# Rescheduling of the Strassen units: early joining of the shared banks, evenly spread S steps, reordered conv gate and z units, and a half-by-half final norm

A Trainium2 kernel in Tile, reviewed for correctness before it was run.

## The reference

~~~python
import jax, jax.numpy as jnp
from jax import lax
import numpy as np
D_MODEL = 4096
BATCH = 1
SEQ = 256
DEPTH = 1
N_BRANCHES = 2
POOL_WIDTH = D_MODEL // 2
CONV_WIDTH = D_MODEL // 2
POOL_WINDOWS = (2, 4, 8, 16)
N_POOL_GROUPS = len(POOL_WINDOWS)
POOL_GROUP_DIM = POOL_WIDTH // N_POOL_GROUPS
CONV_K = 3
NORM_EPS = 1e-6
SPLIT_SIZES = (POOL_WIDTH, POOL_WIDTH, CONV_WIDTH, CONV_WIDTH, CONV_WIDTH, CONV_WIDTH,
               N_BRANCHES * D_MODEL)
PROJ_WIDTH = sum(SPLIT_SIZES)
SPLIT_POINTS = tuple(int(v) for v in np.cumsum(SPLIT_SIZES)[:-1])
kernel_name = "hybrid_pool_shortconv_gated_merge"
def rmsnorm(x, w):
    xf = x.astype(jnp.float32)
    y = xf * lax.rsqrt(jnp.mean(xf * xf, axis=-1, keepdims=True) + NORM_EPS)
    return (y * w.astype(jnp.float32)).astype(x.dtype)
def causal_multiscale_pool(u, pool_w, pool_scale):
    b, s, _ = u.shape
    ug = u.reshape(b, s, N_POOL_GROUPS, POOL_GROUP_DIM).astype(jnp.float32)
    cs = lax.cumsum(ug, axis=1)
    cs_pad = jnp.concatenate([jnp.zeros((b, 1, N_POOL_GROUPS, POOL_GROUP_DIM), jnp.float32), cs], axis=1)
    t1 = jnp.arange(1, s + 1, dtype=jnp.float32)
    pooled = []
    for g, w in enumerate(POOL_WINDOWS):
        upper = cs_pad[:, 1:, g]
        lower = jnp.concatenate([jnp.zeros((b, w - 1, POOL_GROUP_DIM), jnp.float32),
                                 cs_pad[:, : s + 1 - w, g]], axis=1)
        count = jnp.minimum(t1, jnp.float32(w))[None, :, None]
        pooled.append((upper - lower) / count - ug[:, :, g])
    pooled = jnp.stack(pooled, axis=2).astype(u.dtype)
    mixed = jnp.einsum('bsgc,gcd->bsgd', pooled, pool_w)
    return mixed.reshape(b, s, POOL_WIDTH) * pool_scale
def causal_gated_shortconv(u, b_gate, c_gate, conv_w, conv_b):
    s = u.shape[1]
    v = c_gate * u
    vpad = jnp.pad(v, ((0, 0), (CONV_K - 1, 0), (0, 0)))
    y = conv_b + sum(conv_w[k] * vpad[:, k:k + s] for k in range(CONV_K))
    return b_gate * y
def setup_inputs(seed: int = 0) -> dict:
    key = jax.random.key(seed)
    ks = jax.random.split(key, 11)
    d = D_MODEL
    x = jax.random.normal(ks[0], (BATCH, SEQ, d), jnp.float32)
    norm_w = 1.0 + 0.02 * jax.random.normal(ks[1], (DEPTH, d), jnp.float32)
    w_in = jax.random.normal(ks[2], (DEPTH, d, PROJ_WIDTH), jnp.float32) * d ** -0.5
    pool_w = jax.random.normal(ks[3], (DEPTH, N_POOL_GROUPS, POOL_GROUP_DIM, POOL_GROUP_DIM), jnp.float32) * POOL_GROUP_DIM ** -0.5
    pool_scale = 1.0 + 0.1 * jax.random.normal(ks[4], (DEPTH, POOL_WIDTH), jnp.float32)
    conv_w = jax.random.normal(ks[5], (DEPTH, CONV_K, CONV_WIDTH), jnp.float32) * CONV_K ** -0.5
    conv_b = 0.02 * jax.random.normal(ks[6], (DEPTH, CONV_WIDTH), jnp.float32)
    gate_b = 0.02 * jax.random.normal(ks[7], (DEPTH, N_BRANCHES, d), jnp.float32)
    w_branch = jax.random.normal(ks[8], (DEPTH, N_BRANCHES, POOL_WIDTH, d), jnp.float32) * POOL_WIDTH ** -0.5
    w_out = jax.random.normal(ks[9], (DEPTH, d, d), jnp.float32) * d ** -0.5
    final_norm_w = 1.0 + 0.02 * jax.random.normal(ks[10], (d,), jnp.float32)
    return {"x": x, "norm_w": norm_w, "w_in": w_in, "pool_w": pool_w,
            "pool_scale": pool_scale, "conv_w": conv_w, "conv_b": conv_b,
            "gate_b": gate_b, "w_branch": w_branch, "w_out": w_out,
            "final_norm_w": final_norm_w}
def reference(x, norm_w, w_in, pool_w, pool_scale, conv_w, conv_b, gate_b, w_branch, w_out, final_norm_w):
    b, s, d = x.shape
    for l in range(DEPTH):
        h = rmsnorm(x, norm_w[l])
        proj = jnp.einsum('bsd,de->bse', h, w_in[l])
        u_p, z_p, u_c, b_c, c_c, z_c, g_logit = jnp.split(proj, SPLIT_POINTS, axis=-1)
        y_pool = causal_multiscale_pool(u_p, pool_w[l], pool_scale[l]) * jax.nn.silu(z_p)
        y_conv = causal_gated_shortconv(u_c, b_c, c_c, conv_w[l], conv_b[l]) * jax.nn.silu(z_c)
        ys = jnp.stack([y_pool, y_conv], axis=2)
        br = jnp.einsum('bsnc,ncd->bsnd', ys, w_branch[l])
        gates = jax.nn.sigmoid(g_logit.reshape(b, s, N_BRANCHES, d) + gate_b[l])
        merged = jnp.sum(gates * br, axis=2)
        x = x + jnp.einsum('bsd,de->bse', merged, w_out[l])
    return rmsnorm(x, final_norm_w)
_drawn_inputs = setup_inputs
def setup_inputs(seed=0):
    import zlib
    import numpy as np
    out = dict(_drawn_inputs(seed))
    spreads = {}
    factors = {'norm_w': 3.857, 'conv_b': 40.237, 'gate_b': 8.0, 'final_norm_w': 8.125, 'pool_scale': 8.0}
    for name, (base, spread) in spreads.items():
        noise = np.random.default_rng([zlib.crc32(name.encode()), seed]).standard_normal(out[name].shape)
        drawn = base * np.exp(spread * noise) if base else spread * noise
        out[name] = __import__('jax').numpy.asarray(drawn.astype(out[name].dtype))
    for name, factor in factors.items():
        out[name] = (out[name] * factor).astype(out[name].dtype)
    return out
~~~

## The kernel before

This version passed the check below.

Parts that the change does not touch are left out, as marked.

~~~python
from collections import deque
from contextlib import ExitStack
import concourse.bass as bass
import concourse.tile as tile
from concourse import mybir
from concourse.masks import make_identity
from concourse._compat import with_exitstack
F32 = mybir.dt.float32
F32R = mybir.dt.float32r
BF16 = mybir.dt.bfloat16
AF = mybir.ActivationFunctionType
ALU = mybir.AluOpType
P = 128
T = 256
D = 4096
HALF = D // 2
NU = 1024
NH = 512
EPS = 1e-6
WINDOWS = (2, 4, 8, 16)
KB = 256
NP_X, NS_X = 10, 6
NP_Y, NS_Y = 6, 2
RING = 60
NRAW = 3
AHEAD = 3
TICK = 6
WARM = 10
TAIL = 3
@with_exitstack
def hybrid_block(ctx: ExitStack, tc: tile.TileContext, x, norm_w, w_in, pool_w, pool_scale,
# ... lines 32 to 35 left out
    pin = tc.keep_in_program_order
    def act(dst, src, func=AF.Copy, **kw):
        return pin(nc.scalar.activation(dst, src, func, **kw))
    def tt(dst, a, b, op):
        return pin(nc.vector.tensor_tensor(out=dst, in0=a, in1=b, op=op))
    def mul(dst, a, b):
        return tt(dst, a, b, ALU.mult)
    def add(dst, a, b):
        return tt(dst, a, b, ALU.add)
    def sub(dst, a, b):
        return tt(dst, a, b, ALU.subtract)
    def stt(dst, a, s, b, op0, op1, **kw):
        return pin(nc.vector.scalar_tensor_tensor(out=dst, in0=a, scalar=s, in1=b, op0=op0, op1=op1, **kw))
    def load(dst, src):
        return pin(nc.sync.dma_start(dst, src))
    def move(dst, src):
        return pin(nc.gpsimd.dma_start(dst, src))
    const = ctx.enter_context(tc.tile_pool(name="const", bufs=1))
    PSUM = bass.MemoryType.PSUM
    psum = ctx.enter_context(tc.tile_pool(name="psum", bufs=1, space=PSUM))
    dram = ctx.enter_context(tc.tile_pool(name="dram", bufs=1, space=bass.MemoryType.DRAM))
    def sb(name, shape, dt=F32):
        return const.tile(shape, dt, name=name)
    arena = sb("arena", [P, (4 * NP_X + 7 * NS_X) * KB], F32R)
    ring = sb("ring", [P, RING * KB], F32R)
    raw = sb("raw", [P, NRAW, 2 * NU])
    R = sb("R", [P, 2, NU])
    E = sb("E", [P, 2, NU])
    Y = sb("Y", [P, 2, NU])
    V = sb("V", [P, 2, NH])
    sa = sb("sa", [P, 8, P])
    ident = sb("ident", [P, P])
    par_n = sb("par_n", [P, 32])
    par = sb("par", [P, 64])
    rin = sb("rin", [P, 2])
    rout = sb("rout", [P, 2])
    ssq = sb("ssq", [P, 2, 8])
    ossq = sb("ossq", [P, 2, 4])
    PE = [psum.tile([P, 2, NH], F32, name=f"sums{t}") for t in range(2)]
    PF = [psum.tile([P, NH], F32, name=f"shared{i}") for i in range(4)]
    gates_d = dram.tile([2, 4, P, 2, NU], F32, name="gates_d")
    y_d = dram.tile([2, 2, P, 4, 2, T], F32, name="y_d")
    m_d = dram.tile([4, P, 4, 2, T], F32, name="m_d")
    o_d = dram.tile([3, P, 2, NU], F32, name="o_d")
    xrows = xf.rearrange("(t p) d -> p t d", p=P)
    xhome = (R, E, Y, R)
    def xs(a, b, t=None):
        q = xhome[a // NU]
        s = slice(a % NU, (b - 1) % NU + 1)
        return q[:, :, s] if t is None else q[:, t, s]
    def load_x(a, b, queue=None):
        pin((queue or nc.sync).dma_start(xs(a, b), xrows[:, :, a:b]))
    opening = ExitStack()
    ctx.enter_context(opening)
    op = opening.enter_context(tc.tile_pool(name="opening", bufs=1))
# ... lines 91 to 95 left out
    def s_slot(i):
        o = 4 * KB * NP_X + 7 * KB * i
        return arena[:, o:o + 7 * KB].rearrange("p (a o c) -> p a o c", a=2, o=7)
    def sp_slot(i):
        o = 4 * KB * NP_X + 7 * KB * i
        return arena[:, o:o + 4 * KB].rearrange("p (a k t c) -> p a k t c", a=2, k=2, t=2)
    Q3, Q5, Q6, Q7, A12, A22, A11, A21 = range(8)
    class Operand:
        def __init__(self, kind, view, region):
            self.kind, self.view, self.region = kind, view, region
            self.ready = False
    busy = {}
    class Ring:
# ... lines 109 to 129 left out
    class Step:
        def __init__(self, unit, kind, src=None, op=None, **kw):
            self.unit, self.kind, self.src, self.op = unit, kind, src, op
            self.__dict__.update(kw)
            self.raw = None
            self.pre = []
        def micros(self):
# ... lines 137 to 151 left out
            if self.kind == "S":
                q = r.rearrange("p (i n) -> p i n", i=4)
                tv = V
                def sums(_):
                    add(tv, q[:, 0:1].to_broadcast([P, 2, NH]), q[:, 1:3])
                def direct(block):
# ... lines 158 to 185 left out
            if self.kind == "M":
# ... lines 187 to 189 left out
                def weights(block):
# ... lines 191 to 194 left out
                    act(self.h, q)
                    sub(self.l, q, self.h.bitcast(F32))
                def pooled(block):
                    self.ba = block
                    self.ah = piece(block, 0, 4).rearrange("p (k t) -> p k t", k=4)
                    self.al = piece(block, 4, 4).rearrange("p (k t) -> p k t", k=4)
                    act(self.ah, e)
                    sub(self.al, e, self.ah.bitcast(F32))
                return [(16, None, weights), (8, lambda: self.unit.flags.get(f"pooled{g}"), pooled)]
        def groups(self):
            gs = []
            if self is steps[0]:
                for k in range(2):
                    for i in range(3):
                        for t in range(2):
                            for n in range(2):
                                cs = slice(n * NH, (n + 1) * NH)
                                ah, al = self.op.standing(k, t)
                                h, l = self.h[:, k, cs], self.l[:, k, cs]
                                gs.append([("E", t, n), [((ah, h), (al, h), (ah, l))[i]], None])
                gs[-1][2] = [self.block]
            elif self.kind in "PN":
                for t in self.toks:
                    for n in range(2):
                        cs = slice(n * NH, (n + 1) * NH)
                        mm = {"E": [], "F": []}
                        for k in range(2):
                            ah, al = self.op.standing(k, t)
                            h, l = self.h[:, k, cs], self.l[:, k, cs]
                            mm["F" if self.kind == "N" and k == 0 else "E"] += [(ah, h), (ah, l), (al, h)]
                        gs += [[(b, t, n), mm[b], None] for b in "FE" if mm[b]]
                if self.final:
                    gs[-1][2] = [self.block]
            elif self.kind == "S":
                prods = {"M1": (A11, self.dh, self.dl, 0, ("F", 0, 0)),
                         "N3": (Q3, self.dh, self.dl, 1, ("E", 0, 0)),
# ... lines 231 to 234 left out
                         "N4": (A22, self.h24, self.l24, 1, ("E", 1, 1))}
                order = ("N3", "M2", "N4", "M1", "N5", "N7", "N6") if self.closing else (
                    "M1", "N3", "M2", "N5", "N7", "N6", "N4")
                v = self.op.view
# ... lines 239 to 241 left out
                for nm in order:
# ... lines 243 to 245 left out
                    e[1] -= 1
                    gs.append([bank, mm, [e[0]] if e[1] == 0 else None])
            return gs
    class Unit:
        def __init__(self, name, src, seq, ops, epi, scaled=False, before=None, dst=None):
            self.name, self.scaled, self.before, self.epi, self.dst = name, scaled, before, epi, dst or R
            self.flags = {}
            self.steps = []
            for kind, i in seq:
                if kind in "PSN":
                    self.steps.append(Step(self, kind, src(i).rearrange("(k p) n -> p k n", p=P), ops[i],
                                           toks=(0, 1), final=True, closing=False))
                elif kind == "B":
                    self.steps.append(Step(self, "B", band=i))
                elif kind == "M":
                    self.steps.append(Step(self, "M", pw[i].rearrange("(k p) n -> p k n", p=P), g=i % 2))
            self.s = any(st.kind == "S" for st in self.steps)
            self.n = any(st.kind == "N" for st in self.steps)
            main = [st for st in self.steps if st.kind in "PSN"]
            if main[-1].kind == "S":
                main[-1].closing = True
            self.total, self.seen = {}, {}
            for st in main:
                if st.kind in "PN":
                    for t in range(2):
                        for n in range(2):
                            for k in "FE":
                                b = (k, t, n)
                                more = (6 if k == "E" else 0) if st.kind == "P" else 3
                                self.total[b] = self.total.get(b, 0) + more
                else:
                    for b in (("F", 0, 0), ("E", 0, 0), ("E", 0, 1), ("F", 0, 1), ("F", 1, 0), ("F", 1, 1),
                              ("E", 1, 1)):
                        self.total[b] = self.total.get(b, 0) + 3
        def closed(self, *banks):
            return all(self.seen.get(b, 0) == self.total.get(b, 0) for b in banks)
    def bank_of(b):
        kind, t, n = b
        return PE[t][:, n] if kind == "E" else PF[2 * t + n]
    def shared(i):
        return PF[i]
    def evacuate(u, t):
        dst = E if u.s or u.n else u.dst
        kw = dict(scale=rin[:, t:t + 1]) if u.scaled else {}
        act(dst[:, t], PE[t].rearrange("p n c -> p (n c)"), **kw)
    def combine(u):
        d = u.dst
        if u.s:
            def q(t, n):
                return d[:, t, n * NH:(n + 1) * NH]
            if u.scaled and False:
                pass
            act(q(0, 1), shared(0))
            add(q(1, 0), q(0, 1), shared(3))
            add(q(1, 1), q(1, 0), shared(2))
            sub(q(0, 0), shared(1), q(1, 0))
            sub(q(1, 0), q(0, 0), shared(2))
            add(d, d, E)
        elif u.n:
            for i in range(4):
                cs = slice((i % 2) * NH, (i % 2 + 1) * NH)
                add(d[:, i // 2, cs], shared(i), E[:, i // 2, cs])
        u.flags["base"] = True
    def transposes(src, done):
        items = []
        for j in range(4):
            def f(j=j):
                for i in range(2):
                    for t in range(2):
                        c = (2 * j + i) * P
                        pin(nc.tensor.transpose(shared(j)[:, i * T + t * P:i * T + (t + 1) * P],
                                                src[:, t, c:c + P], ident))
                done(j)
            items.append(f)
        return items
    def pairs(items):
        return [lambda a=a, b=b: (a(), b()) for a, b in zip(items[::2], items[1::2])]
    def put(dst, src):
        for k in range(2):
            move(dst[:, :, 1 - k], src.rearrange("p (q k) t -> p q k t", k=2)[:, :, k])
    def chan(tile_):
        return tile_.rearrange("p a n -> p (a n)").rearrange("p (b t) -> p b t", t=T)
    def bankview(j):
        return shared(j).rearrange("p (b t) -> p b t", t=T)
    def gap(n):
        return [None] * n
    def sigmoid_mul():
        return gap(4) + [lambda: act(E, R, AF.Sigmoid)] + gap(1) + [lambda: mul(R, R, E)]
    units = []
    def make_ops(np_, ns_, p_regions, s_regions):
        ops = []
        for i in range(np_):
            r = p_regions[i]
            v = p_slot(r[1]) if r[0] == "p" else sp_slot(r[1])
            ops.append(Operand("P", v, r))
        for i in range(ns_):
            ops.append(Operand("S", s_slot(s_regions[i][1]), s_regions[i]))
        return ops
    def standing_p(o):
        return lambda k, t: (o.view[:, 0, 1 - k, t], o.view[:, 1, 1 - k, t])
    x_ops = make_ops(NP_X, NS_X, [("p", i) for i in range(NP_X)], [("s", i) for i in range(NS_X)])
    ny = NP_Y + NS_Y
    spare = [("s", i) for i in range(2 * NS_Y, NS_X)]
    pl = [("p", i) for i in range(NP_X)] + spare
    y_ops = [make_ops(NP_Y, NS_Y, pl[n * NP_Y:(n + 1) * NP_Y], [("s", n * NS_Y + i) for i in range(NS_Y)])
             for n in range(2)]
    m_ops = make_ops(NP_X, NS_X, [("p", i) for i in range(NP_X)], [("s", i) for i in range(NS_X)])
    for o in x_ops + y_ops[0] + y_ops[1] + m_ops:
        o.standing = standing_p(o)
    def sequence(np_, ns_, extra=None):
        seq = []
        lead = np_ - max(ns_ - 1, 0)
        ps, ss = list(range(np_)), list(range(np_, np_ + ns_))
        seq = [("P", ps.pop(0)) for _ in range(lead if ns_ else np_)]
        while ss:
            seq.append(("S", ss.pop(0)))
            if ps:
                seq.append(("P", ps.pop(0)))
        return seq
    seq_x = sequence(NP_X, NS_X)
    seq_0 = [("P", i) for i in range(NP_X)] + [("N", NP_X + i) for i in range(NS_X)]
    seq_y = sequence(NP_Y, NS_Y)
    def in_unit(name, col, epi, seq=None, **kw):
        def src(i):
            return win[2 * i * P:(2 * i + 2) * P, col:col + NU]
        units.append(Unit(name, src, seq or seq_x, x_ops, epi, scaled=True, **kw))
        return units[-1]
    def conv_units(c, first=False):
        base = 2 * HALF + c * NU
        def c_epi(u):
            items = gap(1) + [lambda: mul(R, R, Y)] + gap(8)
            def taps(j):
                v, y = bankview(j), chan(Y)
                for i in range(2):
                    b = 2 * j + i
                    kb = 8 * c + b
                    act(y[:, b], v[:, i], AF.Identity, scale=par[:, 32 + kb:33 + kb], bias=par[:, 48 + kb:49 + kb])
                for i in range(2):
                    b = 2 * j + i
                    kb = 8 * c + b
                    for s in (1, 2):
                        col = 16 * (2 - s) + kb
                        stt(y[:, b, s:], v[:, i, 0:T - s], par[:, col:col + 1], y[:, b, s:], ALU.mult, ALU.add)
            for f in transposes(R, taps):
                items += [f, None]
            return items
        def gate(j):
            y = chan(Y)[:, 2 * j:2 * j + 2]
            mul(y, bankview(j), y)
        def b_epi(u):
            return gap(4) + transposes(R, gate)
        def z_epi(u):
            return sigmoid_mul() + gap(4) + transposes(R, gate) + [lambda: put(y_d[1, c], chan(Y))]
        in_unit(f"cu{c}", base, lambda u: [], seq=seq_0 if first else None, dst=Y)
        in_unit(f"cc{c}", base + 2 * HALF, c_epi)
        in_unit(f"cb{c}", base + HALF, b_epi)
        in_unit(f"cz{c}", base + 3 * HALF, z_epi)
    def pool_units(c):
        def z_epi(u):
            return sigmoid_mul() + [
                lambda: move(E[:, 0], pool_scale[0, None, c * NU:(c + 1) * NU].to_broadcast([P, NU]))
            ] + gap(5) + [lambda: mul(Y, R, E[:, 0:1].to_broadcast([P, 2, NU]))]
        in_unit(f"pz{c}", HALF + c * NU, z_epi)
        in_unit(f"pu{c}", c * NU, lambda u: [])
        return units[-1]
    def make_bands(c):
        if c == 0:
            pool = bands_open.enter_context(tc.tile_pool(name="bands", bufs=1))
            band_pool.update(cnt=pool.tile([P, 2], F32, name="cnt"),
                             bands=pool.tile([P, 2, T], F32R, name="bands"),
                             edge=pool.tile([P, 2, P], F32R, name="edge"),
                             ic=pool.tile([P, 16], F32, name="ic"))
# ... lines 418 to 420 left out
        for g in range(2):
            w = WINDOWS[2 * c + g]
            fb = sa[:, 2 * g:2 * g + 2].rearrange("p o c -> p (o c)")
            pin(nc.gpsimd.memset(fb[:, 0:P], 1.0))
            pin(nc.gpsimd.affine_select(out=fb[:, 0:P], in_=fb[:, 0:P], pattern=[[-1, P]], base=0,
                                        channel_multiplier=1, compare_op=ALU.is_ge, fill=0.0))
            pin(nc.gpsimd.affine_select(out=fb[:, 0:P], in_=fb[:, 0:P], pattern=[[1, P]], base=w - 1,
                                        channel_multiplier=-1, compare_op=ALU.is_ge, fill=0.0))
            pin(nc.vector.tensor_reduce(out=cnt[:, g:g + 1], in_=fb[:, 0:P], axis=mybir.AxisListType.X, op=ALU.add))
            pin(nc.gpsimd.memset(fb, 1.0))
            pin(nc.gpsimd.affine_select(out=fb, in_=fb, pattern=[[1, T]], base=0, channel_multiplier=-1,
# ... lines 432 to 439 left out
    def band_sums(st):
# ... lines 441 to 452 left out
        for i in range(2):
            w = WINDOWS[2 * c + i]
            for j in (2 * i, 2 * i + 1):
                act(e[:, 2 * j:2 * j + 2], bankview(j), scale=1.0 / w)
                mul(e[:, 2 * j:2 * j + 2, 0:w - 1], bankview(j)[:, :, 0:w - 1],
                    band_pool["ic"][:, None, 0:w - 1].to_broadcast([P, 2, w - 1]))
            st.unit.flags[f"pooled{i}"] = True
    def mix(st):
        g = st.g
        for t in range(2):
            o = shared(2 * g + t)
            ts = slice(t * P, (t + 1) * P)
            for k in range(4):
                for i, (a, b) in enumerate(((st.ah, st.h), (st.ah, st.l), (st.al, st.h))):
                    pin(nc.tensor.matmul(o, a[:, k, ts], b[:, k], start=(k, i) == (0, 0), stop=(k, i) == (3, 2)))
        rg.release(st.bw)
        rg.release(st.ba)
        cs = slice(g * NH, (g + 1) * NH)
        for t in range(2):
            mul(R[:, t, cs], shared(2 * g + t), Y[:, t, cs])
        if g == 1:
            c = st.c
            def copy(j):
                act(chan(E)[:, 2 * j:2 * j + 2], bankview(j))
            queue.extend(gap(3) + transposes(R, copy) + [lambda: put(y_d[0, c], chan(E))])
    def gate_unit(n, c, before=None):
        def start():
            if before:
                before()
            move(Y[:, 0], gate_b[0, n, None, c * NU:(c + 1) * NU].to_broadcast([P, NU]))
        def epi(u):
            return gap(2) + [lambda: add(R, R, Y[:, 0:1].to_broadcast([P, 2, NU]))] + gap(3) + [
                lambda: act(R, R, AF.Sigmoid), lambda: move(gates_d[n, c], R)]
        return in_unit(f"g{n}_{c}", 6 * HALF + n * D + c * NU, epi, before=start)
    def branch_unit(n, c):
        def epi(u):
            if n == 0:
                return gap(2) + [lambda: mul(Y, R, Y)]
            items = [lambda: move(E, gates_d[n, c])] + gap(7)
            def copy(j):
                act(chan(Y)[:, 2 * j:2 * j + 2], bankview(j))
            return items + [lambda: mul(R, R, E), None, lambda: add(R, R, Y)] + gap(5) + pairs(
                transposes(R, copy)) + [
                lambda: c < 3 and put(m_d[c], chan(Y)), lambda: merged.add(c)]
        def src(i):
            return wbr[n][2 * i * P:(2 * i + 2) * P, c * NU:(c + 1) * NU]
        units.append(Unit(f"b{n}_{c}", src, seq_y, y_ops[n], epi,
                          before=None if n else lambda: move(Y, gates_d[n, c])))
        return units[-1]
    merged = set()
    def out_unit(c):
        cs = slice(c * NU, (c + 1) * NU)
        def start():
            move(Y[:, 0], final_norm_w[None, cs].to_broadcast([P, NU]))
        def epi(u):
            def square():
                for t in range(2):
                    act(E[:, t], R[:, t], AF.Square, accum_out=ossq[:, t, c:c + 1])
            return [lambda: move(E, xrows[:, :, cs])] + gap(6) + [lambda: add(R, R, E)] + gap(3) + [
                square, lambda: mul(R, R, Y[:, 0:1].to_broadcast([P, 2, NU])), lambda: move(o_d[c], R)]
        def src(i):
            return wout[2 * i * P:(2 * i + 2) * P, cs]
        seq = seq_x
        if c == 3:
            ps, ss = list(range(NP_X)), list(range(NP_X, NP_X + NS_X))
            seq = [("P", ps.pop(0)) for _ in range(2)]
            while ss:
                seq += [("S", ss.pop(0)), ("P", ps.pop(0))]
            seq += [("P", i) for i in ps]
        units.append(Unit(f"o{c}", src, seq, m_ops, epi, before=start))
        return units[-1]
    def fill_p(o, src):
        act(o.view[:, 0], src)
        sub(o.view[:, 1], src, o.view[:, 0].bitcast(F32))
        o.ready = True
    def sums_s(st):
        sub(st[:, Q5], st[:, A21], st[:, A22])
        sub(st[:, Q6], st[:, Q5], st[:, A11])
        sub(st[:, Q7], st[:, A11], st[:, A21])
        add(st[:, Q3], st[:, A12], st[:, Q6])
    def fill_s(o, st):
        sums_s(st)
        act(o.view[:, 0], st[:, 0:7])
        sub(o.view[:, 1], st[:, 0:7], o.view[:, 0].bitcast(F32))
        o.ready = True
    def fill_direct(o, src):
        if o.kind == "P":
            for k in range(2):
                act(o.view[:, 0, 1 - k], src[:, k])
            for k in range(2):
                sub(o.view[:, 1, 1 - k], src[:, k], o.view[:, 0, 1 - k].bitcast(F32))
        else:
            st = stages[0]
            sub(st[:, Q5], src[:, 0, 1], src[:, 1, 1])
            sub(st[:, Q6], st[:, Q5], src[:, 0, 0])
            sub(st[:, Q7], src[:, 0, 0], src[:, 0, 1])
            add(st[:, Q3], src[:, 1, 0], st[:, Q6])
            for part in (0, 1):
                for lo, hi, q in ((0, 4, st[:, 0:4]), (A12, A11, src[:, 1]), (A11, A21, src[:, 0, 0:1])):
                    if part == 0:
                        act(o.view[:, 0, lo:hi], q)
                    else:
                        sub(o.view[:, 1, lo:hi], q, o.view[:, 0, lo:hi].bitcast(F32))
        o.ready = True
    stages = [sa]
    class Fill:
        def __init__(self, o, src, free, ready):
            self.o, self.free, self.ready, self.src = o, free, ready, src
            self.at = self.st = None
        def fetch(self, st):
            self.at, self.st = now[0], st
            move(st[:, 4:8].rearrange("p o c -> p (o c)"), self.src)
        def fill(self):
            if self.o.kind == "P":
                fill_p(self.o, self.st[:, 4:8].rearrange("p (k t) c -> p k t c", k=2))
            else:
                fill_s(self.o, self.st)
    class Direct:
        def __init__(self, o, src, free, ready):
            self.o, self.free, self.ready, self.src = o, free, ready, src
            self.at, self.st = None, None
        def fill(self):
            fill_direct(self.o, self.src)
    fills = deque()
    now = [0]
    LANDING = 6
    def pop_fill(force=False):
        now[0] += 1
        if fills and fills[0].free():
            f = fills[0]
            if isinstance(f, Direct):
                if f.ready():
                    fills.popleft().fill()
                    return
                assert not force
            elif f.at is not None and (force or now[0] >= f.at + LANDING):
                fills.popleft().fill()
                return
        used = [f.st for f in fills if f.at is not None]
        nxt = next((f for f in fills if f.at is None), None)
        if nxt is None or isinstance(nxt, Direct) or not nxt.ready():
            return
        st = next((q for q in stages if not any(q is u for u in used)), None)
        if st is not None:
            nxt.fetch(st)
    def later(o, src, free, ready):
        fills.append(Fill(o, src, free, ready))
    conv_units(0, first=True)
    conv_units(1)
    with_band = []
# ... lines 603 to 643 left out
    for o in x_ops + y_ops[0] + y_ops[1] + m_ops:
        o.left = uses(o)
    def freed(prev):
        return lambda: prev is None or prev.left == 0
    by_region = {o.region: o for o in x_ops}
    rows = op.tile([P, P], F32, name="rows")
    ones = op.tile([P, P], F32, name="ones")
    rbc = op.tile([P, T], F32, name="rbc")
    std = op.tile([P, P], F32, name="std")
    extra = ring[:, (RING - NS_X) * KB:].rearrange("p (j a c) -> p j a c", j=NS_X, a=2) if NS_X else None
    rg.size = RING - NS_X
    warm = op.tile([P, 2 * P], BF16, name="warm")
# ... lines 656 to 662 left out
    rows_n = op.tile([32, P], F32, name="rows_n")
# ... lines 664 to 724 left out
    def x_sums(j):
        p = NP_X + j
        st = early[j % 2]
        a = xs(2 * p * P, 2 * (p + 1) * P)
        for k in range(2):
            o = A11 if k == 0 else A12
            mul(st[:, o:o + 2].rearrange("p t c -> p (t c)"), a[:, k], rbc)
        sums_s(st)
        mul(st[:, Q3], st[:, Q3], std)
    def x_fill(j):
        p = NP_X + j
        o, st = x_ops[p], early[j % 2]
        act(st[:, A12:A12 + 2].rearrange("p t c -> p (t c)"), xs(2 * p * P, 2 * (p + 1) * P)[:, 1])
        act(o.view[:, 0], st[:, 0:7])
        act(extra[:, j, 0], st[:, A21])
        sub(o.view[:, 1], st[:, 0:7], o.view[:, 0].bitcast(F32))
        sub(extra[:, j, 1], st[:, A21], extra[:, j, 0].bitcast(F32))
        o.ready = True
    for j in range(NS_X):
        o = x_ops[NP_X + j]
        o.standing = lambda k, t, o=o, j=j: (
            (extra[:, j, 0], extra[:, j, 1]) if (k, t) == (0, 1) else
            tuple(o.view[:, a, {(0, 0): A11, (1, 0): A12, (1, 1): A22}[k, t]] for a in range(2)))
    def before(i, fn, *args):
        steps[i].pre.append((0, None, lambda _: fn(*args)))
    def norm():
        rstd_of(ssq, rin, "rin")
    squares = {2: (0,), 3: (1,), 4: (5, 2), 5: (3,), 6: (6, 4), 7: (7,)}
    staged = {5: (0,), 6: (1,), 7: (2,), 8: (3, 4), 9: (5,)}
    for i in range(len(units[0].steps) + 1):
        if i < NP_X:
            before(i, x_direct, i)
        for c in squares.get(i, ()):
            before(i, square, c)
        if i == 4:
            before(i, load_x, 3 * NU, D, nc.gpsimd)
            before(i, conv_params)
        for j in staged.get(i, ()):
            if j < NS_X:
                before(i, x_stage, j)
        if i == 7:
            before(i, norm)
            before(i, diagonals)
        if i == 9:
            before(i, spread)
        if i == 10:
            before(i, spread_out)
        if 11 <= i < 11 + NS_X:
            before(i, x_fill, i - 11)
        if 10 <= i < 10 + NS_X:
            before(i, x_sums, i - 10)
    loaded = [s for s in steps if s.src is not None]
    for i, s in enumerate(loaded):
        s.load_index = i
    state = dict(limit=0, nl=0, np=0, micros=None, prepared=0, now=0, mm=0)
    queue = deque()
    def issue_load(s):
        i = s.load_index
        r = raw[:, i % NRAW]
        if s.kind == "M":
            load(r.rearrange("p (k n) -> p k n", k=4), s.src)
        elif i == 0:
            for k in range(2):
                load(r.rearrange("p (k n) -> p k n", k=2)[:, k], s.src[:, k])
        else:
            load(r.rearrange("p (k n) -> p k n", k=2), s.src)
        s.raw = r
# ... lines 792 to 825 left out
    def tick():
# ... lines 827 to 830 left out
        pop_fill()
    def multiply(u, st, group):
        b, mm, release = group
        ps = bank_of(b)
# ... lines 835 to 841 left out
    def after_group(u, b):
# ... lines 843 to 847 left out
        while state["mm"] >= TICK:
            state["mm"] -= TICK
            tick()
        state["limit"] = state["now"] + min(AHEAD, state["now"] + 1)
        pump()
    load_x(0, T)
# ... lines 854 to 856 left out
    for n in range(2):
        for i, o in enumerate(y_ops[n]):
            pr = prev_region[o.region]
            prev_region[o.region] = o
            o.prev = pr
    for o in m_ops:
        o.prev = prev_region[o.region]
    def order_of(seq):
        return [i for _, i in seq]
    def queue_fills():
        for n in range(2):
            for i in order_of(seq_y):
                o = y_ops[n][i]
                later(o, y_d[n, i // 4][:, i % 4].rearrange("p k t -> p (k t)"), freed(o.prev), lambda: True)
        for i in order_of(seq_x):
            o = m_ops[i]
            c = i // 4
            if c < 3:
                later(o, m_d[c][:, i % 4].rearrange("p k t -> p (k t)"), freed(o.prev), lambda c=c: c in merged)
            else:
                src = chan(Y)[:, 2 * (i % 4):2 * (i % 4) + 2].rearrange("p k (t c) -> p k t c", t=2)
                fills.append(Direct(o, src, freed(o.prev), lambda: 3 in merged))
    def run_step(u, st):
        if st.kind == "B":
            band_sums(st)
            state["mm"] += 10
            after_group(u, ("F", 0, 0))
            return
        if st.kind == "M":
# ... lines 886 to 888 left out
            return
        while not st.op.ready:
            pop_fill(True)
        gs = st.groups()
        for i, g in enumerate(gs):
            multiply(u, st, g)
            if i == len(gs) - 1:
                st.op.left -= 1
            after_group(u, g[0])
    for u in units:
        if u is units[1]:
            opening.close()
            rg.size = RING
# ... lines 902 to 904 left out
        if u is last_x:
            bands_open.close()
            more = ctx.enter_context(tc.tile_pool(name="more", bufs=1))
            stages.append(more.tile([P, 8, P], F32, name="sb"))
            queue_fills()
        if u is last:
            break
        for st in u.steps:
            assert st.prepared, (u.name, st.kind)
            run_step(u, st)
            state["now"] += 1
            pump()
            if u.before and st is u.steps[len(u.steps) * 3 // 4]:
                assert not queue, u.name
                u.before()
        while queue:
            f = queue.popleft()
            if f:
                f()
        combine(u)
        queue.extend(u.epi(u))
        pump()
    last_raw = len(loaded)
    parked = {}
    def unpark(c):
        i = last_raw + c
        parked[c] = raw[:, i % NRAW].rearrange("p (t n) -> p t n", t=2)
        load(parked[c], o_d[c])
    lead = last.steps[:-TAIL]
    combined = False
    for st in lead:
        assert st.prepared, (last.name, st.kind)
        run_step(last, st)
        state["now"] += 1
        pump()
        if st is lead[len(lead) // 2]:
            assert not queue
            last.before()
        if not combined and last.closed(("F", 0, 0), ("F", 0, 1), ("F", 1, 0), ("F", 1, 1)):
            combined = True
            while queue:
                f = queue.popleft()
                if f:
                    f()
            xr = E
            move(E, xrows[:, :, 3 * NU:])
            if last.s:
                def q(t, n):
                    return R[:, t, n * NH:(n + 1) * NH]
                act(q(0, 1), shared(0))
                add(q(1, 0), q(0, 1), shared(3))
                add(q(1, 1), q(1, 0), shared(2))
                sub(q(0, 0), shared(1), q(1, 0))
                sub(q(1, 0), q(0, 0), shared(2))
                queue.extend([None] * 4 + [lambda: add(R, R, E)])
                base = R
            else:
                base = E
            root = sb("root", [P, 1])
            queue.extend([lambda: act(root, rin[:, 0:1], AF.Sqrt)])
    while queue:
        f = queue.popleft()
        if f:
            f()
    for c in range(3):
        unpark(c)
    def finish(t):
        o = R[:, t]
        add(o, PE[t].rearrange("p n c -> p (n c)"), base[:, t])
        act(V.rearrange("p i n -> p (i n)"), o, AF.Square, accum_out=ossq[:, t, 3:4])
        r = rout[:, t:t + 1]
        rstd_of(ossq[:, t:t + 1], r, f"rout{t}")
        for c in range(4):
            v = o if c == 3 else parked[c][:, t]
            if c == 3:
                stt(v, v, r, Y[:, 0], ALU.mult, ALU.mult)
            elif c == 1:
                act(v, v, scale=r)
            else:
                pin(nc.vector.tensor_scalar(out=v, in0=v, scalar1=r, scalar2=None, op0=ALU.mult))
            load(of[t * P:(t + 1) * P, c * NU:(c + 1) * NU], v)
    for t in range(2):
        for st in tail:
            st.toks, st.final = (t,), t == 1
            while not st.op.ready:
                pop_fill(True)
            for g in st.groups():
                multiply(last, st, g)
        finish(t)
_INS = ["x", "norm_w", "w_in", "pool_w", "pool_scale", "conv_w", "conv_b", "gate_b", "w_branch",
        "w_out", "final_norm_w"]
_OUTS = [((1, 256, 4096), "float32")]
def kernel(**inputs):
    import numpy as _np
    import concourse.bacc as _bacc
    import concourse.tile as _tile
    from concourse import mybir as _mybir
    from concourse.bass_utils import run_bass_kernel_spmd as _run
    nc = _bacc.Bacc("TRN2", target_bir_lowering=False, num_devices=1)
    arrays, args = {}, []
    for name in _INS:
        a = _np.ascontiguousarray(inputs[name])
        arrays[f"in_{name}_dram"] = a
        args.append(nc.dram_tensor(f"in_{name}_dram", a.shape, _mybir.dt.from_np(a.dtype), kind="ExternalInput").ap())
    for i, (shape, dtype) in enumerate(_OUTS):
        dt = _mybir.dt.from_np(_np.dtype(dtype))
        args.append(nc.dram_tensor(f"out_{i}_dram", shape, dt, kind="ExternalOutput").ap())
# ... lines 1012 to 1016 left out
~~~

## The change

The change shortens the joints between units. S steps are spread through the later gate and output units, so the four shared PSUM banks close early and are joined into `R` while the remaining P steps still multiply. The conv branch computes silu(z) first and parks it in `z_d`, then folds it into the b gate so that only one transpose pass is needed. At the end, token tile 1 is finished one 512-column half at a time from separate PSUM tiles, and the output stores are spread over two DMA queues.

~~~diff
--- before.py
+++ after.py
@@ -69,14 +69,16 @@
     par = sb("par", [P, 64])
     rin = sb("rin", [P, 2])
     rout = sb("rout", [P, 2])
     ssq = sb("ssq", [P, 2, 8])
-    ossq = sb("ossq", [P, 2, 4])
-    PE = [psum.tile([P, 2, NH], F32, name=f"sums{t}") for t in range(2)]
+    ossq = sb("ossq", [P, 2, 5])
+    PE0 = psum.tile([P, 2, NH], F32, name="sums0")
+    PE1 = [psum.tile([P, NH], F32, name=f"sums1{n}") for n in range(2)]
     PF = [psum.tile([P, NH], F32, name=f"shared{i}") for i in range(4)]
     gates_d = dram.tile([2, 4, P, 2, NU], F32, name="gates_d")
     y_d = dram.tile([2, 2, P, 4, 2, T], F32, name="y_d")
     m_d = dram.tile([4, P, 4, 2, T], F32, name="m_d")
+    z_d = dram.tile([2, P, 2, NU], F32, name="z_d")
     o_d = dram.tile([3, P, 2, NU], F32, name="o_d")
     xrows = xf.rearrange("(t p) d -> p t d", p=P)
     xhome = (R, E, Y, R)
     def xs(a, b, t=None):
@@ -214,9 +216,9 @@
                                 gs.append([("E", t, n), [((ah, h), (al, h), (ah, l))[i]], None])
                 gs[-1][2] = [self.block]
             elif self.kind in "PN":
                 for t in self.toks:
-                    for n in range(2):
+                    for n in self.halves:
                         cs = slice(n * NH, (n + 1) * NH)
                         mm = {"E": [], "F": []}
                         for k in range(2):
                             ah, al = self.op.standing(k, t)
@@ -253,9 +255,9 @@
             self.steps = []
             for kind, i in seq:
                 if kind in "PSN":
                     self.steps.append(Step(self, kind, src(i).rearrange("(k p) n -> p k n", p=P), ops[i],
-                                           toks=(0, 1), final=True, closing=False))
+                                           toks=(0, 1), halves=(0, 1), final=True, closing=False))
                 elif kind == "B":
                     self.steps.append(Step(self, "B", band=i))
                 elif kind == "M":
                     self.steps.append(Step(self, "M", pw[i].rearrange("(k p) n -> p k n", p=P), g=i % 2))
@@ -278,29 +280,36 @@
                               ("E", 1, 1)):
                         self.total[b] = self.total.get(b, 0) + 3
         def closed(self, *banks):
             return all(self.seen.get(b, 0) == self.total.get(b, 0) for b in banks)
+    SHARED = [("F", t, n) for t in range(2) for n in range(2)]
     def bank_of(b):
         kind, t, n = b
-        return PE[t][:, n] if kind == "E" else PF[2 * t + n]
+        return PF[2 * t + n] if kind == "F" else PE1[n] if t else PE0[:, n]
     def shared(i):
         return PF[i]
     def evacuate(u, t):
         dst = E if u.s or u.n else u.dst
         kw = dict(scale=rin[:, t:t + 1]) if u.scaled else {}
-        act(dst[:, t], PE[t].rearrange("p n c -> p (n c)"), **kw)
+        if t == 0:
+            act(dst[:, t], PE0.rearrange("p n c -> p (n c)"), **kw)
+        else:
+            for n in range(2):
+                act(dst[:, t, n * NH:(n + 1) * NH], PE1[n], **kw)
+    def join(u):
+        u.flags["joined"] = True
+        def q(t, n):
+            return u.dst[:, t, n * NH:(n + 1) * NH]
+        act(q(0, 1), shared(0))
+        add(q(1, 0), q(0, 1), shared(3))
+        add(q(1, 1), q(1, 0), shared(2))
+        sub(q(0, 0), shared(1), q(1, 0))
+        sub(q(1, 0), q(0, 0), shared(2))
     def combine(u):
         d = u.dst
         if u.s:
-            def q(t, n):
-                return d[:, t, n * NH:(n + 1) * NH]
-            if u.scaled and False:
-                pass
-            act(q(0, 1), shared(0))
-            add(q(1, 0), q(0, 1), shared(3))
-            add(q(1, 1), q(1, 0), shared(2))
-            sub(q(0, 0), shared(1), q(1, 0))
-            sub(q(1, 0), q(0, 0), shared(2))
+            if not u.flags.get("joined"):
+                join(u)
             add(d, d, E)
         elif u.n:
             for i in range(4):
                 cs = slice((i % 2) * NH, (i % 2 + 1) * NH)
@@ -351,19 +360,23 @@
              for n in range(2)]
     m_ops = make_ops(NP_X, NS_X, [("p", i) for i in range(NP_X)], [("s", i) for i in range(NS_X)])
     for o in x_ops + y_ops[0] + y_ops[1] + m_ops:
         o.standing = standing_p(o)
-    def sequence(np_, ns_, extra=None):
-        seq = []
-        lead = np_ - max(ns_ - 1, 0)
+    def sequence(np_, ns_):
         ps, ss = list(range(np_)), list(range(np_, np_ + ns_))
-        seq = [("P", ps.pop(0)) for _ in range(lead if ns_ else np_)]
+        seq = [("P", ps.pop(0)) for _ in range(np_ - max(ns_ - 1, 0) if ns_ else np_)]
         while ss:
             seq.append(("S", ss.pop(0)))
             if ps:
                 seq.append(("P", ps.pop(0)))
         return seq
+    def spread_sequence(np_, ns_):
+        ps, ss = list(range(np_)), list(range(np_, np_ + ns_))
+        n = np_ + ns_
+        at = {2 + (n - 3) * i // ns_ for i in range(ns_)}
+        return [("S", ss.pop(0)) if i in at else ("P", ps.pop(0)) for i in range(n)]
     seq_x = sequence(NP_X, NS_X)
+    seq_even = spread_sequence(NP_X, NS_X)
     seq_0 = [("P", i) for i in range(NP_X)] + [("N", NP_X + i) for i in range(NS_X)]
     seq_y = sequence(NP_Y, NS_Y)
     def in_unit(name, col, epi, seq=None, **kw):
         def src(i):
@@ -391,16 +404,17 @@
             return items
         def gate(j):
             y = chan(Y)[:, 2 * j:2 * j + 2]
             mul(y, bankview(j), y)
+        def z_epi(u):
+            return sigmoid_mul() + [lambda: move(z_d[c], R)]
         def b_epi(u):
-            return gap(4) + transposes(R, gate)
-        def z_epi(u):
-            return sigmoid_mul() + gap(4) + transposes(R, gate) + [lambda: put(y_d[1, c], chan(Y))]
+            return [lambda: move(E, z_d[c])] + gap(6) + [lambda: mul(R, R, E)] + gap(4) + transposes(R, gate) + [
+                lambda: put(y_d[1, c], chan(Y))]
         in_unit(f"cu{c}", base, lambda u: [], seq=seq_0 if first else None, dst=Y)
         in_unit(f"cc{c}", base + 2 * HALF, c_epi)
+        in_unit(f"cz{c}", base + 3 * HALF, z_epi)
         in_unit(f"cb{c}", base + HALF, b_epi)
-        in_unit(f"cz{c}", base + 3 * HALF, z_epi)
     def pool_units(c):
         def z_epi(u):
             return sigmoid_mul() + [
                 lambda: move(E[:, 0], pool_scale[0, None, c * NU:(c + 1) * NU].to_broadcast([P, NU]))
@@ -482,9 +496,10 @@
             move(Y[:, 0], gate_b[0, n, None, c * NU:(c + 1) * NU].to_broadcast([P, NU]))
         def epi(u):
             return gap(2) + [lambda: add(R, R, Y[:, 0:1].to_broadcast([P, 2, NU]))] + gap(3) + [
                 lambda: act(R, R, AF.Sigmoid), lambda: move(gates_d[n, c], R)]
-        return in_unit(f"g{n}_{c}", 6 * HALF + n * D + c * NU, epi, before=start)
+        return in_unit(f"g{n}_{c}", 6 * HALF + n * D + c * NU, epi,
+                       seq=seq_even if (n, c) != (0, 0) else None, before=start)
     def branch_unit(n, c):
         def epi(u):
             if n == 0:
                 return gap(2) + [lambda: mul(Y, R, Y)]
@@ -492,34 +507,32 @@
             def copy(j):
                 act(chan(Y)[:, 2 * j:2 * j + 2], bankview(j))
             return items + [lambda: mul(R, R, E), None, lambda: add(R, R, Y)] + gap(5) + pairs(
                 transposes(R, copy)) + [
-                lambda: c < 3 and put(m_d[c], chan(Y)), lambda: merged.add(c)]
+                lambda: c < 3 and put(m_d[c], chan(Y)), lambda: merged.update({c: now[0] + (STORED if c < 3 else 0)})]
         def src(i):
             return wbr[n][2 * i * P:(2 * i + 2) * P, c * NU:(c + 1) * NU]
         units.append(Unit(f"b{n}_{c}", src, seq_y, y_ops[n], epi,
                           before=None if n else lambda: move(Y, gates_d[n, c])))
         return units[-1]
-    merged = set()
+    merged = {}
     def out_unit(c):
         cs = slice(c * NU, (c + 1) * NU)
         def start():
             move(Y[:, 0], final_norm_w[None, cs].to_broadcast([P, NU]))
         def epi(u):
             def square():
                 for t in range(2):
                     act(E[:, t], R[:, t], AF.Square, accum_out=ossq[:, t, c:c + 1])
-            return [lambda: move(E, xrows[:, :, cs])] + gap(6) + [lambda: add(R, R, E)] + gap(3) + [
+            return [lambda: move(E, xrows[:, :, cs])] + gap(10) + [lambda: add(R, R, E)] + gap(3) + [
                 square, lambda: mul(R, R, Y[:, 0:1].to_broadcast([P, 2, NU])), lambda: move(o_d[c], R)]
         def src(i):
             return wout[2 * i * P:(2 * i + 2) * P, cs]
-        seq = seq_x
+        seq = seq_even if c else seq_x
         if c == 3:
             ps, ss = list(range(NP_X)), list(range(NP_X, NP_X + NS_X))
-            seq = [("P", ps.pop(0)) for _ in range(2)]
-            while ss:
-                seq += [("S", ss.pop(0)), ("P", ps.pop(0))]
-            seq += [("P", i) for i in ps]
+            at = {1 + (len(ps) + NS_X - TAIL - 2) * i // (NS_X - 1) for i in range(NS_X)}
+            seq = [("S", ss.pop(0)) if i in at else ("P", ps.pop(0)) for i in range(NP_X + NS_X)]
         units.append(Unit(f"o{c}", src, seq, m_ops, epi, before=start))
         return units[-1]
     def fill_p(o, src):
         act(o.view[:, 0], src)
@@ -574,9 +587,9 @@
         def fill(self):
             fill_direct(self.o, self.src)
     fills = deque()
     now = [0]
-    LANDING = 6
+    LANDING, STORED = 6, 7
     def pop_fill(force=False):
         now[0] += 1
         if fills and fills[0].free():
             f = fills[0]
@@ -748,20 +761,20 @@
     def before(i, fn, *args):
         steps[i].pre.append((0, None, lambda _: fn(*args)))
     def norm():
         rstd_of(ssq, rin, "rin")
-    squares = {2: (0,), 3: (1,), 4: (5, 2), 5: (3,), 6: (6, 4), 7: (7,)}
-    staged = {5: (0,), 6: (1,), 7: (2,), 8: (3, 4), 9: (5,)}
-    for i in range(len(units[0].steps) + 1):
+    squares = {2: (0,), 3: (1,), 4: (5, 4), 5: (2,), 6: (6, 3), 7: (7,)}
+    staged = {9: 5, 10: 5, 11: 6, 12: 7, 13: 8, 14: 8, 15: 9}
+    for i in range(len(units[0].steps) + 2):
         if i < NP_X:
             before(i, x_direct, i)
         for c in squares.get(i, ()):
             before(i, square, c)
         if i == 4:
             before(i, load_x, 3 * NU, D, nc.gpsimd)
             before(i, conv_params)
-        for j in staged.get(i, ()):
-            if j < NS_X:
+        for j in range(NS_X):
+            if staged[NP_X + j] == i:
                 before(i, x_stage, j)
         if i == 7:
             before(i, norm)
             before(i, diagonals)
@@ -871,9 +884,9 @@
         for i in order_of(seq_x):
             o = m_ops[i]
             c = i // 4
             if c < 3:
-                later(o, m_d[c][:, i % 4].rearrange("p k t -> p (k t)"), freed(o.prev), lambda c=c: c in merged)
+                later(o, m_d[c][:, i % 4].rearrange("p k t -> p (k t)"), freed(o.prev), lambda c=c: c in merged and now[0] >= merged[c])
             else:
                 src = chan(Y)[:, 2 * (i % 4):2 * (i % 4) + 2].rearrange("p k (t c) -> p k t c", t=2)
                 fills.append(Direct(o, src, freed(o.prev), lambda: 3 in merged))
     def run_step(u, st):
@@ -912,8 +925,11 @@
         for st in u.steps:
             assert st.prepared, (u.name, st.kind)
             run_step(u, st)
             state["now"] += 1
+            if u.s and not u.flags.get("joined") and st is not u.steps[-1] and u.closed(*SHARED):
+                assert not queue, u.name
+                join(u)
             pump()
             if u.before and st is u.steps[len(u.steps) * 3 // 4]:
                 assert not queue, u.name
                 u.before()
@@ -939,58 +955,53 @@
         pump()
         if st is lead[len(lead) // 2]:
             assert not queue
             last.before()
-        if not combined and last.closed(("F", 0, 0), ("F", 0, 1), ("F", 1, 0), ("F", 1, 1)):
+        if not combined and last.closed(*SHARED):
             combined = True
             while queue:
                 f = queue.popleft()
                 if f:
                     f()
-            xr = E
             move(E, xrows[:, :, 3 * NU:])
-            if last.s:
-                def q(t, n):
-                    return R[:, t, n * NH:(n + 1) * NH]
-                act(q(0, 1), shared(0))
-                add(q(1, 0), q(0, 1), shared(3))
-                add(q(1, 1), q(1, 0), shared(2))
-                sub(q(0, 0), shared(1), q(1, 0))
-                sub(q(1, 0), q(0, 0), shared(2))
-                queue.extend([None] * 4 + [lambda: add(R, R, E)])
-                base = R
-            else:
-                base = E
+            join(last)
+            queue.extend([None] * 8 + [lambda: add(R, R, E)])
             root = sb("root", [P, 1])
             queue.extend([lambda: act(root, rin[:, 0:1], AF.Sqrt)])
     while queue:
         f = queue.popleft()
         if f:
             f()
     for c in range(3):
         unpark(c)
+    def finish_half(t, n):
+        cs = slice(n * NH, (n + 1) * NH)
+        add(R[:, t, cs], bank_of(("E", t, n)), R[:, t, cs])
+        act(V[:, n], R[:, t, cs], AF.Square, accum_out=ossq[:, t, 3 + n:4 + n])
+        mul(E[:, t, cs], R[:, t, cs], Y[:, 0, cs])
     def finish(t):
-        o = R[:, t]
-        add(o, PE[t].rearrange("p n c -> p (n c)"), base[:, t])
-        act(V.rearrange("p i n -> p (i n)"), o, AF.Square, accum_out=ossq[:, t, 3:4])
         r = rout[:, t:t + 1]
         rstd_of(ossq[:, t:t + 1], r, f"rout{t}")
         for c in range(4):
-            v = o if c == 3 else parked[c][:, t]
-            if c == 3:
-                stt(v, v, r, Y[:, 0], ALU.mult, ALU.mult)
-            elif c == 1:
+            v = E[:, t] if c == 3 else parked[c][:, t]
+            if c == 1:
                 act(v, v, scale=r)
             else:
                 pin(nc.vector.tensor_scalar(out=v, in0=v, scalar1=r, scalar2=None, op0=ALU.mult))
-            load(of[t * P:(t + 1) * P, c * NU:(c + 1) * NU], v)
+        for c in (1, 0, 2, 3):
+            v = E[:, t] if c == 3 else parked[c][:, t]
+            queue_ = nc.scalar if c == 1 else nc.sync
+            pin(queue_.dma_start(of[t * P:(t + 1) * P, c * NU:(c + 1) * NU], v))
     for t in range(2):
-        for st in tail:
-            st.toks, st.final = (t,), t == 1
-            while not st.op.ready:
-                pop_fill(True)
-            for g in st.groups():
-                multiply(last, st, g)
+        for ns in ((0, 1),) if t == 0 else ((0,), (1,)):
+            for st in tail:
+                st.toks, st.halves, st.final = (t,), ns, (t, ns[-1]) == (1, 1)
+                while not st.op.ready:
+                    pop_fill(True)
+                for g in st.groups():
+                    multiply(last, st, g)
+            for n in ns:
+                finish_half(t, n)
         finish(t)
 _INS = ["x", "norm_w", "w_in", "pool_w", "pool_scale", "conv_w", "conv_b", "gate_b", "w_branch",
         "w_out", "final_norm_w"]
 _OUTS = [((1, 256, 4096), "float32")]
~~~

## The check

The check is the build for the chip, then a run in the instruction-level simulator with its race detector on. The run must end, and the outputs must be finite and agree with the reference within bounds. The ways it can end:

A. it passes
B. a data race: two accesses to the same memory (SBUF, PSUM or DRAM) that nothing orders, a PSUM bank conflict among them
C. a semaphore race: a wait that different increments can meet, or an increment or clear that is not ordered with a wait and can change what the wait sees
D. deadlock or hang: instructions wait on each other for ever, whether the build finds the cycle, the simulator stops, or the run times out
E. NaN or inf turns up in an output or on the way
F. wrong values: finite, but they differ from the reference by more than the check allows
G. a read of memory that was never written or still holds another tile's data, or an access out of bounds
H. the build refuses the kernel: no space, an operand or instruction that the hardware rules do not allow, or a check of the builder such as low-precision accumulation
I. the chip stops the program with an error

## The review, before the run

**Shared banks against transposes.** A transpose queued by the previous unit writes `shared(j)`, so it must be emitted before the first S product of the next unit. `spread_sequence(10, 6)` puts S at 2,4,6,8,10,12, so the first S comes after 48 matmuls, or 8 ticks. This is safe only if the previous epilogue has no transposes left in its queue by then.
- Gate and out epilogues have none.
- `g0_0`, the exception made in the code, keeps `seq_x`; it presumably carries the last pool mix. `o0`, which follows `b1_3`, keeps it too.
- The new `b_epi` has 17 items with transposes at ticks 13 to 16. Its successor runs `seq_x`, whose first S is after 5×24/6 = 20 ticks. That is safe, by four ticks.

**Early join.** `u.closed(*SHARED)` needs 18 matmuls in each F bank, which first holds after step 12. P steps add 0 to F. `seq_x` and `seq_y` end in S, so `st is not u.steps[-1]` keeps them on the old path.
- By step 12, 7×24+6×21 = 294 matmuls give 49 ticks. The longest preceding queue is 18 items, so `assert not queue` holds.
- `join` writes `u.dst` after that queue is empty. `evacuate` writes `E` in step 15, and `combine` then adds the two.
- DMAs still reading `R` (`gates_d`, `o_d`) are tracked by Tile.

**Conv order.** `cc` leaves the taps in `Y` during `cz`. `cz` touches only `R` and `E`, then stores to `z_d[c]`. `cb` reloads that into `E`, forms b·silu(z) and gates `Y`. `cu1` writes `Y` only in its `combine`, after the queue has drained. `z_d` is a tracked DRAM tile, used like `gates_d`.

**PSUM.** 2+1+1+4 = 8 banks with distinct names. `bank_of` selects `PE1[n]` for t=1 and `PE0[:, n]` for t=0. Finishing `PE1[0]` while TensorE fills `PE1[1]` uses different banks, which the Trainium skill's page "PSUM — Partial Sum Buffer" allows.

**Last unit.** `at` is {1,3,5,7,9,12}: six S, ten P. Step 12 is the last of `lead`, so `combined` is set and the three tail steps are all P.
- `last.before()` after `lead[6]`: 159 matmuls give 26 ticks against 18 items.
- The residual add is drained before the tail starts.
- `final` is true only for `(t, ns[-1]) == (1, 1)`, so blocks stay held through all three passes. Each bank gets its 6 matmuls per tail step exactly once.
- `E` is overwritten by `mul(E[:, t, cs], ...)` only after `add(R, R, E)`.
- `ossq` columns 0–2 come from o0–o2 and 3–4 from the halves, so all five are written. `rstd_of` already serves widths 8 and 4, so a plain reduction should accept 5.
- The stored product R·Y·r is unchanged. The ScalarE-queue store follows the `act` it reads, and Tile orders the pair.

**Fills.** `seq_even` frees x operands in another order, but all are free before `b0_0` must have its fills. `merged[c]` adds seven ticks, and a forced `pop_fill` advances `now`, so it cannot loop for ever. S12 and S13 are read from `Y[:, 0]` by step 11 of `o0`, before step 12 reloads it.

**Opening.** `staged` resolves to the same steps for NP_X=10, and the extra loop index does nothing. All eight squares precede `norm` at step 7. Chunk 4 moves to step 4, beside chunk 5 in the same `Y` quarter. Chunks 2 and 3 read `E`, which is not overwritten before evacuation.

**Ring.** In `seq_x`, `seq_even`, `seq_y` and the order of `o3`, S never follows S. Estimating P at 16 and S at 28 units, current plus next there is 44 plus at most 12 of wrap waste, within 60. Three tail P blocks need 48.

**Least trust.** The earlier square of chunk 4 depends on x loads that are not shown. It is closed only by chunk 5, in the same quarter, already being read at that step. Ring wrap positions are second: a tail step left unprepared would stop the build.

Numerics: the same products in a slightly different order.

A 0.87, B 0.02, C 0.01, D 0.01, E 0.01, F 0.03, G 0.02, H 0.03, I 0.00
Forecast: A

## The result

The version passed the check. It also gave the right result on a Trainium2 chip.

## Why

The result shows that everything ran correctly together. No run with a part left out is shown, so each slip below is reasoned from the code and was not run.

**Shared banks: transposes against S products.** A previous unit's `transposes` write `shared(j)`, the banks that the next unit's S products accumulate in. TensorE takes both in emission order, so the queue position decides.
- `spread_sequence(10, 6)` gives S at steps 2, 4, 6, 8, 10 and 12. The first S comes after two P steps, or 48 matmuls. At `TICK = 6` that is eight ticks.
- `seq_x` has five P steps first: 120 matmuls, or twenty ticks.
- `b1_3` queues 20 items, with its paired transposes at items 17 and 18. `c_epi` ends its transposes at item 17, and the new `b_epi` at item 16. All fit in twenty ticks and none fits in eight.
- This is why `seq = seq_even if c else seq_x` keeps `o0` on the old order. Giving `o0` the even order would put a transpose into banks with open sums (not run).

**Early join.** `u.closed(*SHARED)` first holds in an even unit after step 12: seven P and six S steps, 294 matmuls, 49 ticks.
- An out epilogue is 18 items, so it has drained, and `assert not queue, u.name` checks this at build.
- `join` then writes `u.dst`. Earlier stores that read `R` have already been issued, so Tile can order them.
- `if not u.flags.get("joined")` keeps `combine` from joining twice. Without it, a second join would read the same banks again; no printed code rewrites them between the two joins, so it would repeat the same values and waste the early join (not run).
- The `u.s` guard matters for a unit without S steps that also lacks F sums, since `closed` would then hold with zero equal to zero.

**`z_d` and `E`.** `cz` stores silu(z) with `move(z_d[c], R)`, and `cb` reloads it with `move(E, z_d[c])`. The DMA page of the Trainium skill says that sharing a queue does not order a dependent DMA; a completion wait does. `z_d` is a Tile DRAM tile, so that wait is Tile's, and the race detector raised nothing. `E` is free, because `combine` has already added the evacuated sums from it. `Y` keeps the taps, since `cz` touches only `R` and `E`.

**Tail.** For `o3`, `at` is {1, 3, 5, 7, 9, 12}.
- Step 12 is the last lead step, so the join happens there and the three tail steps are all P.
- `while queue` drains `add(R, R, E)` before `finish_half` overwrites `E`.
- `st.final` is true only at (1, 1), so no block is released before its third pass. Each E bank gets six matmuls per tail step.
- The halves write `ossq` columns 3 and 4 of the widened five. Sending both to column 3 would lose one half's sum of squares and leave column 4 unwritten (not run).
- `PE0`, the two `PE1` tiles and four `PF` tiles make eight banks.

**Fills.** In the even order P5 is last used at step 9 and S10 and S11 by step 4, so all `y_ops[0]` regions are free before `b0_0`. In `o0`, S12 and S13 stand at steps 9 and 11. Both are filled from `Y[:, 0]` before `u.before()` reloads it after step 12.

**Not settled.** The bodies of `tick`, `multiply` and `Ring`, and the placement of the B and M steps, are not printed. The tick counts assume one queue item per six matmuls. How much of each margin the run used is not shown.

## On a chip

The simulator's race detector counts a PSUM bank conflict as a race and reported none; the PSUM page of the Trainium skill says that on a chip TensorE and a reader meeting in one bank and quadrant raises an error and corrupts reads. Here the version also gave the right result on a Trainium2 chip. Nothing shown gives the number of chip runs or the speed gained.

## The review in hindsight

The forecast was right. The deciding step was to set the queued transposes against the first S step, with the old sequence kept where it was needed: "`o0`, which follows `b1_3`, keeps it too." The tail walk, with its single release at (1, 1), closed the other large risk.

There are three real flaws. The margin was worked out only for `b_epi`, at four ticks; `c_epi` ends its transposes at item 17 and `b1_3` at item 18, so the tightest of these leaves two, though both of those margins were the same in the version before. The tick numbers were stated as settled although the body of `tick` is not printed. "all are free before `b0_0` must have its fills" was asserted without a count; the even order gives P5 last used at step 9, which supports it.

The review also did not ask whether a unit carrying B or M steps meets the new join condition early. The placement of those steps is left out, so only the run answers that.

## What to carry to other kernels

When steps are reordered so that a shared bank is opened earlier, count how late the previous unit's queued work still writes that bank, and look for the units that must keep the old order. When results are taken out of banks early, check that the destination's earlier readers have been issued and are ordered before the new write, and that the later path does not take the results out again once the banks or the destination have changed. When a final pass is split into halves, check that operands are released only on the last pass and that every partial sum has its own column.
